# A change to a kernel

A Trainium2 kernel in raw Bass. Each change is traced through the code before it is run; then its result is given, and at the end why.

## The inputs

From the reference program:

~~~python
D_MODEL = 1024
BATCH = 1
SEQ = 512
DEPTH = 1
GRID_W = 64
CTX_LEN = 256
D_MIX = D_MODEL
GLA_WIDTH = D_MIX // 2
POOL_WIDTH = D_MIX - GLA_WIDTH
GLA_HEADS = 4
GLA_DV = GLA_WIDTH // GLA_HEADS
GLA_DK = GLA_DV // 2
GLA_QK = GLA_HEADS * GLA_DK
GATE_RANK = 16
GATE_NORMALIZER = 16.0
GLA_CHUNK = 64
POOL_GROUPS = 4
POOL_GC = POOL_WIDTH // POOL_GROUPS
POOL_WINDOWS = (2, 4, 8, 16)
N_EXPERTS = 32
TOP_K = 4
D_FF = D_MODEL
SWIGLU_LIMIT = 7.0
SWIGLU_ALPHA = 1.702
EXPERT_BLOCK = 128
N_MOD = 6
EPS = 1e-6
D_IN = 2 * GLA_QK + 2 * GLA_WIDTH + 2 * GATE_RANK + POOL_WIDTH
SPLIT_POINTS = (GLA_QK, 2 * GLA_QK, 2 * GLA_QK + GLA_WIDTH, 2 * GLA_QK + 2 * GLA_WIDTH,
                2 * GLA_QK + 2 * GLA_WIDTH + GATE_RANK, 2 * GLA_QK + 2 * GLA_WIDTH + 2 * GATE_RANK)
CHUNK = 64
D_MIX_2 = D_MODEL
N_GROUPS = 4
GW = D_MIX_2 // N_GROUPS
HEAD_DIM = 64
N_HEADS_GROUP = GW // HEAD_DIM
ATTN_LEFT_CHUNKS = 8
N_BAND = ATTN_LEFT_CHUNKS + 1
REL_CLIP = 256
NEG_INF = -1e30
def setup_inputs(seed=0):
    out = dict(first_inputs(seed))
    for name, value in second_inputs(seed + 1).items():
        if name != "x":
            out[name + "_2"] = value
    return out
def setup_inputs(seed=0):
    import zlib
    import numpy as np
    out = dict(_drawn_inputs(seed))
    spreads = {}
    factors = {'norm_mix_w': 3.553,
     'gla_norm_w': 6.421,
     'b_router': 20.713,
     'b_gu': 33.716,
     'b_down': 39.03,
     'attn_rel_bias_2': 2.909,
     'rwkv_w2_2': 4.448,
     'rwkv_a0_2': 2.799,
     'rwkv_ln_b_2': 5.35,
     'lru_ba_2': 64.0,
     'lru_bx_2': 41.637,
     'norm_mlp_w': 8.0}
    for name, (base, spread) in spreads.items():
        noise = np.random.default_rng([zlib.crc32(name.encode()), seed]).standard_normal(out[name].shape)
        drawn = base * np.exp(spread * noise) if base else spread * noise
        out[name] = __import__('jax').numpy.asarray(drawn.astype(out[name].dtype))
    for name, factor in factors.items():
        out[name] = (out[name] * factor).astype(out[name].dtype)
    return out
~~~

## The kernel

This version passes the check below. Parts that the changes do not touch are left out, as marked.

~~~python
from contextlib import ExitStack
import numpy as np
import concourse.bass as bass
from concourse import mybir
F32 = mybir.dt.float32
I32 = mybir.dt.int32
U32 = mybir.dt.uint32
BF16 = mybir.dt.bfloat16
F16 = mybir.dt.float16
ALU = mybir.AluOpType
ACT = mybir.ActivationFunctionType
AX_X = mybir.AxisListType.X
P = 128
D = 1024
KD = D // P
T = 512
TT = T // P
# ... lines 18 to 20 left out
CH = 64
# ... lines 22 to 36 left out
SLOTS = 6
# ... lines 38 to 42 left out
class Weights:
    def __init__(self, nc, top, k, a):
        self.buf = k.W
        self.jobs = []
        self.first = {}
# ... lines 48 to 64 left out
        self.slot = [home(n) for n in range(len(self.jobs))]
        self.loaded = [top.enter_context(nc.semaphore(f"weights_loaded_{s}")) for s in range(SLOTS)]
        self.used = top.enter_context(nc.semaphore("weights_used"))
    def tile(self, n):
        kk, w = self.jobs[n][1]
        s = self.slot[n]
        return self.buf[:, s * SLOT:s * SLOT + kk * w].rearrange("p (k n) -> p k n", k=kk)
# ... lines 72 to 86 left out
class Kit:
# ... lines 88 to 91 left out
    def semaphore(self, name):
        self.count += 1
        self.taken.append(self.nc.alloc_semaphore(name=f"{name}_{self.count}"))
# ... lines 95 to 103 left out
    def link(ins):
        count[0] += 1
        ins.then_inc(sem, 1)
        eng.wait_ge(sem, count[0])
    return link
def scratch(k, slot, offset, *dims):
    lo = slot * SLOT + offset
    v = k.W[:, lo:lo + int(np.prod(dims))]
    if len(dims) == 1:
        return v
    names = "abcd"[:len(dims)]
    return v.rearrange(f"p ({' '.join(names)}) -> p {' '.join(names)}", **dict(zip(names, dims)))
PROJ_POOL, PROJ_K, PROJ_Q, PROJ_V, PROJ_G, PROJ_END = 0, 4, 8, 10, 16, 20
STATE_TILES = (4, 5, 0, 3, 1, 2)
ADA_COLUMNS = (0, 2, 1, 3, 6, 7, 8, 9, 4, 5, 10, 11)
ADA_HOME = (0, 1, 2, 3) + (0,) * 8
ADA_TURN = (1, 1, 1, 1) + tuple(range(2, 10))
NO_ROW = 4 * T * 4
POOL_STEPS = sum(5 + 2 * (q + 1) for q in range(4))
def phase_first(nc, k, a, moe, ex):
    ps = k.ps
    with ExitStack() as st:
        sem = lambda n: k.semaphore(n)
        sb = lambda n, s, d=F32: st.enter_context(nc.sbuf_tensor(n, s, d))
        slot = [scratch(k, s, 0, KD, 512) for s in range(3)] + [scratch(k, 3, 2048, KD, 512)]
# ... lines 129 to 156 left out
        junk, rows, rows2, brows = late[:, 0:D], late[0:2 * KD, D:D + P], late[:, D + P:D + 2 * P], late[0:48, D + 2 * P:D + 3 * P]
        bcol, bg = sb("b_ada_cols", [P, 48]), k.high[:, 3584:4096]
        sig, narrow = sb("sigmoid_c", [P, 2 * KD]), moe.parts[:, 512:768].rearrange("p (k n) -> p k n", k=KD)
# ... lines 160 to 166 left out
        hot = late[:, 1024:1536].rearrange("p (i q e) -> p i q e", i=TT, q=TOPK)
# ... lines 168 to 172 left out
        br, base, shw, before = sb("b_router_sb", [P, E_]), sb("logit_base", [P, E_]), sb("shift_w", [P, E_]), sb("M_before", [P, 2, E_])
        selc = sb("sel_cols", [96, E_])
        r_ms, r_rt = sb("r_ms", [P, TT]), sb("r_rt", [P, TT])
        vals, idx, idxf = sb("vals", [P, TT, 8]), sb("idx", [P, TT, 8], U32), sb("idxf", [P, TT, 8])
        gaps, destf = moe.weights, sb("destf", [P, TT * TOPK])
        nb, nbi = sb("nb", [P, E_]), sb("nb_int", [P, E_], I32)
# ... lines 179 to 185 stand in the diff
        x_in = [sem(f"x_in_{i}") for i in range(NT)]
        res_in = sem("residual_in")
# ... lines 188 to 194 left out
        tr, kdone, u, sdone, sc, masked, summed = (sem(n) for n in ("kd_tr", "kd_done", "u", "s_done", "scores", "masked", "a_sum"))
# ... lines 196 to 205 left out
        gate = lambda t: ADA_COLUMNS[t] // 2 in (2, 5)
# ... lines 207 to 220 left out
        jobs = [(lambda kk, m=m: w_pool_in[:, kk, tile(m)], lambda kk: hT[:, kk, 0:T], T) for m in range(4)]
# ... lines 222 to 457 left out
        def _(pe):
# ... lines 459 to 468 left out
            def spread(t):
# ... lines 470 to 754 left out
        def _(dve):
# ... lines 756 to 1051 left out
            spread = lambda t, n: t.rearrange("p (j o) -> p j o", o=1).to_broadcast([P, t.shape[1], n])
            link(dve.tensor_tensor(lo_rows, iota[:, 0:SUB].rearrange("p (o l) -> p o l", o=1).to_broadcast([P, TT * TOPK, SUB]), spread(dlof[:], SUB), ALU.is_equal))
            dve.tensor_tensor(lo_rows, lo_rows, spread(y_of[:], SUB), ALU.mult).then_inc(lod, 1)
            for js in (slice(0, 8), slice(8, 16)):
# ... lines 1056 to 1063 stand in the diff
def constants():
    s, t = np.arange(P)[:, None], np.arange(P)[None, :]
    same = (s // CH) == (t // CH)
    upper = s < t
    ones64 = same.astype(np.float32) / CH
# ... lines 1069 to 1071 left out
    for q in range(4):
        wd = 2 << q
        lo, hi = wd // 2, wd - 1 - wd // 2
        cnt = lambda n: np.minimum(np.arange(n) + hi + 1, n) - np.maximum(np.arange(n) - lo, 0)
        inv[0, q] = (1.0 / (cnt(8)[:, None] * cnt(64)[None, :]).astype(np.float32)).reshape(T)
    return {
# ... lines 1078 to 1081 left out
        "const_ones64": ones64,
        "const_hg_masks": np.stack([(s // (2 * l) == u // (2 * l)) & (s % (2 * l) < l) & (u % (2 * l) >= l) for l in (1, 2, 4, 8, 16, 32)], 1).astype(np.int32),
        "const_solve_masks": np.stack([(s // (2 * l) == u // (2 * l)) & (s % (2 * l) < l) & (u % (2 * l) >= l) for l in (1, 2, 4, 8, 16, 32)], 1).astype(np.float32),
# ... lines 1085 to 1090 stand in the diff
        "const_sel": (np.arange(96)[:, None] % E_ == np.arange(E_)[None, :]).astype(np.float32),
    }
def program(nc, a, out):
    k = Kit(nc)
    with ExitStack() as top:
        gsb = lambda n, s, d=F32: top.enter_context(nc.sbuf_tensor(n, s, d))
        k.W = gsb("W", [P, SLOTS * SLOT])
        k.ps = [top.enter_context(nc.psum_tensor(f"ps{i}", [P, 512], F32)) for i in range(8)]
        k.ident = gsb("ident", [P, P])
# ... lines 1100 to 1105 left out
        k.y = nc.dram_tensor("moe_y", (NO_ROW + P, D // 4), F32).ap()
        with ExitStack() as moe:
            sb = lambda n, s, d=F32: moe.enter_context(nc.sbuf_tensor(n, s, d))
            k.high = sb("W_high", [P, HIGH_CHUNKS * CHUNK])
            m = Names()
# ... lines 1111 to 1117 stand in the diff
            m.sel = m.parts[0:96, 3 * D // 2:].bitcast(BF16)
            m.no_row = sb("no_row", [P, 2])
            m.x_rows, m.y_rows = sb("x_rows", [P, 256]), sb("y_rows", [P, 256])
            m.idx4, m.y_idx = sb("slot_rows", [P, MAX_SUBS + 2], I32), sb("slot_results", [P, MAX_SUBS + 2], I32)
            ex = Experts(nc, k, a)
# ... lines 1123 to 1129 left out
E_ = 32
TOPK = 4
SUB = 32
MAX_SUBS = 128
GU_CHUNKS = 8
CHUNKS = GU_CHUNKS + 4
CHUNK = 2048
FIRST_LAG = 2
HOMES = [("W", c) for c in (0, 1, 8, 10)] + [("H", 0), ("H", 1), ("T", 0), ("T", 1)] + [("W", c) for c in (11, 6, 7, 2, 3, 4, 5)] + [("H", 3), ("H", 4), ("H", 5), ("W", 9), ("H", 2), ("R", 0), ("R", 1)]
MOE_SLOTS = len(HOMES)
BY_PE = 2
ADDS = TOPK - BY_PE + 2
EARLY_COLS = (128, 256)
HIGH_CHUNKS = 6
class Experts:
    def __init__(self, nc, k, a):
        self.mem = {"W": k.W, "H": k.high, "T": k.turned, "R": k.h[:].rearrange("p a b -> p (a b)")}
# ... lines 1147 to 1149 left out
    def view(self, n):
        mem, c = HOMES[n % MOE_SLOTS]
# ... lines 1152 to 1160 left out
def phase_moe(nc, k, a, w, m, ex, hT_all):
    ps = k.ps
    with ExitStack() as st:
        sem = lambda n: k.semaphore(n)
        sb = lambda n, s, d=F32: st.enter_context(nc.sbuf_tensor(n, s, d))
# ... lines 1166 to 1168 left out
        gate, sig, up, hid = (sb(n, [P, 256]) for n in ("gate", "sig", "up", "hidden"))
        hT = sb("hidden_turned", [P, KD, SUB])
        yb, g4 = m.y_rows, sb("gate_quarters", [P, 256])
        xs_2, hT_2, yb_2 = sb("x_modulated_2", [P, KD, SUB]), sb("hidden_turned_2", [P, KD, SUB]), k.gate_rows[:, 1, 0:256]
        idx_set, x_in, x_turn, x_scaled, x_ready = (sem(n) for n in ("idx_set", "x_rows_in", "x_turn", "x_scaled", "x_ready"))
        gu_done, gated, upd, sigd, prod, hid_ready, h_ready = (sem(n) for n in ("gu_done", "gated", "up_done", "sig_done", "prod", "hid_ready", "h_ready"))
        gathers, scatters = sem("gathers"), sem("scatters")
# ... lines 1176 to 1182 stand in the diff
        ex.read = [sem(f"chunk_read_{c}") for c in range(CHUNKS)]
        combine = Combine(nc, k, st, w, m, hT_all, hid, (gate, up, sig))
        block = st.enter_context(nc.Block())
        gu_bank, down_bank, gu_bank_2, down_bank_2 = ps[0], ps[1], ps[2], ps[3]
        LAST = E_ - 1
        def quarter(v, j):
            return v.rearrange("p s (c j m) -> p s c j m", c=4, j=4)[:, :, :, j, :]
        gu_out = lambda j, bank=gu_bank: bank[SUB * j:SUB * (j + 1), :].rearrange("p (s c m) -> p s c m", s=2, c=4)
        def total(eng):
# ... lines 1192 to 1201 stand in the diff
                for n in range(e * CHUNKS + MOE_SLOTS, min((e + 1) * CHUNKS + MOE_SLOTS, E_ * CHUNKS)):
                    sp.wait_ge(ex.read[(n - MOE_SLOTS) % CHUNKS], subs)
                    ex.load(sp, n)
                if e == E_ - 1:
# ... lines 1206 to 1216 stand in the diff
            def gather(out, column, landed):
                pool.indirect_dma_start(out, None, m.xn, bass.IndirectOffsetOnAxis(ap=column, axis=0), bounds_check=4 * T - 1, oob_is_err=False).then_inc(landed, 16)
            def next_gather(u, ahead):
                before = u + (ahead - 1)
                pool.wait_ge(x_in, before * 16)
                pool.wait_ge(x_turn, u + ahead)
                pool.tensor_copy(rows_idx[:], m.idx4[:, bass.ds(u + ahead, 1)]).then_inc(idx_set, 1)
                pool.wait_ge(idx_set, before)
                pool.sem_inc(gathers, 1)
                gather(xg[:], rows_idx[:, 0:1], x_in)
            def scatter(u, held=yb[:]):
                pool.wait_ge(y_out, u * 16 + 16)
                pool.tensor_copy(to_idx[:, 0:1], m.y_idx[:, bass.ds(u, 1)]).then_inc(to_set, 1)
                pool.wait_ge(to_set, u + 1)
                pool.wait_ge(y_ready, u + 2)
                pool.sem_inc(scatters, 1)
                pool.indirect_dma_start(m.y, bass.IndirectOffsetOnAxis(ap=to_idx[:, 0:1], axis=0), held, None, bounds_check=NO_ROW - 1, oob_is_err=False).then_inc(y_out, 16)
            def scatter_pair(u):
                pool.wait_ge(y_out, u * 16 + 16)
                pool.tensor_copy(to_idx[:], m.y_idx[:, bass.ds(u, 2)]).then_inc(to_set, 2)
                for part, held in enumerate((yb[:], yb_2)):
                    pool.wait_ge(to_set, u + 1)
                    pool.wait_ge(y_ready, u + (part + 2))
                    pool.sem_inc(scatters, 1)
# ... lines 1241 to 1247 stand in the diff
            end = total(pool)
            with pool.Fori(0, start, 2) as i:
                u = pool.snap(i)
                next_gather(u, 2)
                next_gather(u, 3)
                scatter_pair(u)
            next_gather(start, 2)
            with pool.Fori(start, last_but_one) as i:
                u = pool.snap(i)
                next_gather(u, 3)
                scatter(u)
            next_gather(first, 1)
            scatter(last_but_one)
            scatter(pool.value_load(m.table[0:1, E_ + 1:E_ + 2], min_val=2 * LAST - 1, max_val=MAX_SUBS - 3))
# ... lines 1262 to 1269 stand in the diff
        @block.tensor
        def _(pe):
            def gate_up(e, u, fresh):
# ... lines 1273 to 1275 left out
                for kk in range(KD):
                    n = e * CHUNKS + kk
                    if fresh:
                        ex.wait(pe, n)
                    for j in range(4):
                        last = pe.matmul(gu_out(j), xs[:, kk, :], quarter(ex.view(n), j), start=kk == 0, stop=False)
                    last.then_inc(ex.read[kk], 1)
# ... lines 1283 to 1321 left out
            def down_pair(e, u, lag):
                pe.wait_ge(y_ready, u + 1)
                sel = m.sel[:, e * SUB:(e + 1) * SUB]
                for step in range(GU_CHUNKS // 2 + lag):
                    for rows, bank, ready, c in ((hT, down_bank, 1, step), (hT_2, down_bank_2, 2, step - lag)):
                        if 0 <= c < GU_CHUNKS // 2:
# ... lines 1328 to 1330 left out
                            if ready == 1:
                                ex.wait(pe, n)
                            for kk in (2 * c, 2 * c + 1):
                                for j in range(4):
                                    last = pe.matmul(bank[SUB * j:SUB * (j + 1), 0:256], rows[:, kk, :],
                                                     ex.view(n)[:, kk % 2, j * 256:(j + 1) * 256], start=kk == 0, stop=False)
                            last.then_inc(ex.read[GU_CHUNKS + c], 1)
                            if kk == KD - 1:
# ... lines 1339 to 1344 stand in the diff
                if e in (0, LAST):
                    if e:
                        down(e - 1, lo - 1, False)
                    with pe.Fori(lo if e else 0, hi, 2) as i:
                        u = pe.snap(i)
# ... lines 1350 to 1356 stand in the diff
                    down(e - 1, lo - 1, False)
                with pe.Fori(lo + 1, hi) as i:
# ... lines 1359 to 1362 left out
        def _(act):
            def sigmoid(u):
# ... lines 1365 to 1370 stand in the diff
            act.wait_ge(hid_ready, end)
            act.wait_ge(shares, 3)
            combine.scalar(act)
        @block.vector
        def _(dve):
            by_row = lambda t: t[:].rearrange("p (c x k) -> p c x k", c=4, k=2)
            wide = lambda i: k.modc[:, i, :, 0].rearrange("p (q o) -> p q o", o=1).to_broadcast([P, KD, SUB])
            def place_x(u, rows=xs, landed=None, held=xg):
# ... lines 1379 to 1386 left out
                dve.tensor_tensor(rows[:], xmul[:], wide(2), ALU.add).then_inc(x_ready, 1)
            dve.sem_inc(gated, 1)
            dve.sem_inc(upd, 1)
            for j in range(4):
                r = slice(SUB * j, SUB * (j + 1))
                dve.tensor_copy(g4[r, :], k.gate_rows[r, 1, 256 * j:256 * (j + 1)]).then_inc(g4_ready, 1)
            dve.wait_ge(g4_ready, 4)
            dve.tensor_reduce(share[:], m.weights[:], AX_X, ALU.add).then_inc(shares, 1)
            dve.wait_ge(shares, 1)
# ... lines 1396 to 1401 stand in the diff
                dve.tensor_scalar(up[:], gu_bank[:, 256:512], SWIGLU_LIMIT, -SWIGLU_LIMIT, ALU.min, ALU.max).then_inc(upd, 1)
                place_x(u + 1)
                dve.wait_ge(upd, u + 2)
                dve.wait_ge(gated, u + 2)
                dve.scalar_tensor_tensor(out=up[:], in0=up[:], scalar=1.0, in1=gate[:], op0=ALU.add, op1=ALU.mult).then_inc(prod, 1)
                dve.wait_ge(prod, u + 1)
                dve.wait_ge(sigd, u + 1)
                dve.tensor_tensor(hid[:].rearrange("p (c k x) -> p c x k", c=4, k=2), by_row(up), by_row(sig), ALU.mult).then_inc(hid_ready, 1)
# ... lines 1410 to 1412 left out
                dve.wait_ge(y_ready, u + 1)
                dve.transpose(hT[:].rearrange("p k t -> p (k t)"), hid[:]).then_inc(h_ready, 1)
            def result(u):
                dve.wait_ge(y_out, u * 16 + 16)
                dve.wait_ge(down_done, u + 1)
                dve.tensor_tensor(yb[:], down_bank[:, 0:256], g4[:], ALU.mult).then_inc(y_ready, 1)
# ... lines 1419 to 1431 left out
            def results(u):
                dve.wait_ge(y_out, u * 16 + 16)
                dve.wait_ge(down_done, u + 1)
                dve.tensor_tensor(yb[:], down_bank[:, 0:256], g4[:], ALU.mult).then_inc(y_ready, 1)
                dve.wait_ge(down_done, u + 2)
                dve.tensor_tensor(yb_2, down_bank_2[:, 0:256], g4[:], ALU.mult).then_inc(y_ready, 1)
            place_x(0, landed=x_first, held=yb)
            start = dve.value_load(m.table[0:1, 1:2], min_val=2, max_val=MAX_SUBS - 2)
            with dve.Fori(0, start, 2) as i:
# ... lines 1441 to 1445 left out
                results(u)
            sub_block(start, False)
            first = dve.value_load(m.table[0:1, LAST:LAST + 1], min_val=2 * LAST, max_val=MAX_SUBS - 2)
            with dve.Fori(start + 1, first) as i:
# ... lines 1450 to 1497 stand in the diff
    def keep(self, i):
        return self.k.h[:, i, :], self.gained[:, i, :], self.root[:, i, 0:1]
    def vector(self, dve):
        k, m, hT = self.k, self.m, self.hT
        ps, root, VR = k.ps, self.root, VEC["norm_mix_pre_2"]
        def add(i, q):
            dve.wait_ge(self.got[i][q], 16)
            if q > BY_PE:
# ... lines 1506 to 1512 stand in the diff
                half = k.h[:, i, 512 * s:512 * s + 512]
                dve.wait_ge(self.summed, 2 * i + s + 1)
                dve.tensor_tensor(half, ps[2 * i + s][:], half, ALU.add).then_inc(self.added, 1)
        def scales(i):
# ... lines 1517 to 1521 left out
            dve.tensor_scalar(self.diag[:, i % 2, :], k.ident[:], root[:, i, 1:2], None, ALU.mult).then_inc(self.diags, 1)
        def gain(i):
            dve.wait_ge(self.added, ADDS * (i + 1))
# ... lines 1525 to 1539 left out
    def gpsimd(self, pool):
        ms, root, eps_v = self.ms, self.root, self.eps_v
        link = linker(pool, self.vch)
        for i in range(TT):
# ... lines 1544 to 1546 left out
            pool.tensor_scalar(root[:, i, 1:2], ms[:, i, 1:2], 1.0 / D, eps_v[:, i:i + 1], ALU.mult, ALU.add).then_inc(self.means, 1)
            if i < TT - 1:
                continue
            pool.wait_ge(self.rec, i + 1)
            pool.wait_ge(self.sq, 2 * i + 2)
# ... lines 1552 to 1567 stand in the diff
                for kk in range(4):
                    last = pe.matmul(ps[2 * i + s][:, tile(kk)], self.gained[:, i, tile(4 * s + kk)], self.diag[:, i % 2, :], start=True, stop=True)
                last.then_inc(self.tr, 1)
        sums(0)
        sums(1)
        sums(2)
        def project(j, col):
            if j == 0:
                pe.wait_ge(self.ev_a, 4)
                self.w.wait(pe, first)
            for kk in range(KD):
                pe.matmul(ps[j][:, 0:T // 2], self.w.tile(first)[:, kk, col:col + P], self.hT[:, kk, 0:T // 2], start=kk == 0, stop=kk == KD - 1)
        first = self.w.first["in2"]
        turn(0)
        sums(3)
        turn(1)
        turn(2)
        project(0, EARLY_COLS[0])
        turn(3)
        project(1, EARLY_COLS[1])
    def scalar(self, act):
        k, ms, root, hT = self.k, self.ms, self.root, self.hT
        ps, VR, tile = k.ps, VEC["norm_mix_pre_2"], lambda i: slice(i * P, (i + 1) * P)
        def squares(i):
            act.wait_ge(self.added, ADDS * (i + 1))
            act.activation(self.junk, k.h[:, i, :], ACT.Square, accum_out=ms[:, i, 0:1]).then_inc(self.sq, 1)
            act.wait_ge(self.sq, 2 * i + 1)
            act.wait_ge(self.gains, i + 1)
            act.activation(self.junk, self.gained[:, i, :], ACT.Square, accum_out=ms[:, i, 1:2]).then_inc(self.sq, 1)
            act.wait_ge(self.sq, 2 * i + 2)
        def roots(i):
            act.wait_ge(self.means, i + 1)
            act.activation(root[:, i, :], root[:, i, :], ACT.Sqrt).then_inc(self.sd, 1)
        def turned(i, s):
            act.wait_ge(self.tr, 2 * i + s + 1)
            for kk in range(4 * s, 4 * s + 4):
                last = act.activation(hT[:, kk, tile(i)], ps[2 * i + s][:, tile(kk % 4)], ACT.Copy, scale=k.vec[:, VR + kk:VR + kk + 1])
            last.then_inc(self.ev_a, 1)
        def keep(i):
            out, gained, scale = self.keep(i)
            act.wait_ge(self.rec, i + 1)
            act.activation(out, gained, ACT.Copy, scale=scale).then_inc(self.kept, 1)
        def route(i):
            for q in range(BY_PE):
                act.activation(self.route[i % 3][:, q, :], k.ident[:], ACT.Copy, scale=self.m.weights[:, i, q:q + 1]).then_inc(self.routes, 1)
        for i in range(3):
            route(i)
        squares(0)
        act.wait_ge(self.summed, 2)
        route(3)
        roots(0)
        for i in range(1, TT - 1):
            squares(i)
            turned(i - 1, 0)
            roots(i)
            turned(i - 1, 1)
            keep(i - 1)
        squares(TT - 1)
        roots(TT - 1)
        turned(TT - 2, 0)
        keep(TT - 2)
        turned(TT - 1, 0)
        act.wait_ge(self.kept, TT - 1)
        act.wait_ge(self.ev_a, 2 * TT - 2)
# ... lines 1632 to 1639 left out
class Mix:
    def __init__(self, nc, k, stack, room, mixT, hT):
        sb = lambda n, s, d=F32: stack.enter_context(nc.sbuf_tensor(n, s, d))
        at = KD * T
# ... lines 1644 to 1646 left out
        self.lo = room[:, at + 20 * T:at + 21 * T]
# ... lines 1648 to 1653 left out
        W = lambda slot, i: scratch(k, slot, 1024 * i, 2, T)
        M = [mixT[:, 2 * i:2 * i + 2, :] for i in range(4)]
        G = [k.gate_rows[:, i, :].rearrange("p (m t) -> p m t", m=2) for i in range(2)]
        X = [W(2, i) for i in range(4)]
# ... lines 1658 to 1675 left out
        self.LT, self.TT, self.Lak, self.T = (pairs(W(5, i)) for i in range(4))
# ... lines 1677 to 1688 left out
def phase_mix_first(nc, k, a, w, hT, x):
    ps = k.ps
    L = w.first["in2"]
    jobs = []
    def feat(tile, col, dst):
        jobs.append((L + tile, lambda kk: w.tile(L + tile)[:, kk, col:col + P], lambda kk: hT[:, kk, :], T, dst))
    def tok(tile, col, dst):
        for i in range(TT):
            jobs.append((L + tile, lambda kk, i=i: hT[:, kk, i * P:(i + 1) * P], lambda kk: w.tile(L + tile)[:, kk, col:col + 256], 256, dst[:, i, :]))
# ... lines 1698 to 1711 left out
    with ExitStack() as st:
        sem = lambda n: k.semaphore(n)
        sb = lambda n, s, d=F32: st.enter_context(nc.sbuf_tensor(n, s, d))
# ... lines 1715 to 1938 left out
        def _(dve):
# ... lines 1940 to 2068 left out
            def place(j):
                for par in range(2):
                    dve.wait_ge(lev, 2 * j + par + 1)
                    src = ps[4 + 2 * (j % 2) + par][:].rearrange("p (q t) -> p q t", t=CH)
                    if j == 0:
                        dve.tensor_tensor(par_heads(x.A, par), src, x.eye[:, :].rearrange("p (o t) -> p o t", o=1).to_broadcast([P, 8, CH]), ALU.mult).then_inc(cp, 1)
                    else:
                        dve.copy_predicated(par_heads(x.A, par), masks[:, j - 1:j, :].to_broadcast([P, 8, CH]), src).then_inc(cp, 1)
# ... lines 2077 to 2104 left out
def phase_mix_second(nc, k, a, w, x, hT, room, hid):
    ps = k.ps
    LV = 6
    O2 = w.first["out2"]
    with ExitStack() as st:
        sem = lambda n: k.semaphore(n)
        sb = lambda n, s, d=F32: st.enter_context(nc.sbuf_tensor(n, s, d))
# ... lines 2112 to 2126 left out
        up = Up(nc, k, w, st, hT, hid, out2)
# ... lines 2128 to 2167 left out
        def _(pe):
# ... lines 2169 to 2277 left out
            for c in range(2):
                for i in range(TT):
                    n = 2 * i + c
                    for h in range(4):
                        rows, col = halfs[h % 2], (h // 2) * 256 + i * CH
# ... lines 2283 to 2588 left out
class PostNorm:
    def __init__(self, nc, k, st, tag, wrow, room):
        sem = lambda n: k.semaphore(n + tag)
        sb = lambda n, s, d=F32: st.enter_context(nc.sbuf_tensor(n + tag, s, d))
# ... lines 2593 to 2595 left out
        self.w_in, self.sq, self.vch, self.summed, self.sd, self.done = (sem(n) for n in ("post_w_in", "post_sq", "post_vch", "post_sum", "post_sd", "post_done"))
    def sync(self, sp):
        sp.dma_start(self.w.rearrange("p a b -> p (a b)"), self.wrow.rearrange("(o d) -> o d", o=1).to_broadcast([P, D])).then_inc(self.w_in, 16)
    def scalar(self, act, i, mm):
        for s in range(2):
            act.wait_ge(mm, 2 * i + s + 1)
            act.activation(self.junk, self.k.ps[2 * i + s][:], ACT.Square, accum_out=self.ms[:, i, s:s + 1]).then_inc(self.sq, 1)
            act.wait_ge(self.sq, 2 * i + s + 1)
        act.wait_ge(self.summed, i + 1)
        act.activation(self.rt[:, i:i + 1], self.rt[:, i:i + 1], ACT.Sqrt, scale=1.0 / D).then_inc(self.sd, 1)
# ... lines 2606 to 2621 left out
class Out2:
    EARLY = (2, 3, 6, 7, 0, 1)
    LATE = (4, 5)
    def __init__(self, nc, k, a, w, st, mixT, hT, room):
        sem = lambda n: k.semaphore(n)
        sb = lambda n, s, d=F32: st.enter_context(nc.sbuf_tensor(n, s, d))
# ... lines 2628 to 2645 left out
    def end(self, pe, i, half):
# ... lines 2647 to 2649 left out
    def tensor(self, pe, up):
        self.end(pe, 0, 0)
        self.end(pe, 0, 1)
        self.end(pe, 1, 0)
        self.end(pe, 1, 1)
        for i in (2, 3):
            for half in range(2):
                self.begin(pe, i, half)
                self.end(pe, i, half)
                if i == 2:
                    self.turn(pe, half)
                else:
                    pe.wait_ge(self.mm, 2 * i + half + 1)
                    pe.sem_inc(self.w.used, 1)
        self.turn(pe, 2)
        up.begin(pe)
        self.turn(pe, 3)
    def scalar(self, act):
        for i in range(TT):
            self.post.scalar(act, i, self.mm)
            for s in range(2):
                act.wait_ge(self.post.done, 2 * i + s + 1)
                act.activation(self.junk[:, 0:512], self.k.h[:, i, s * 512:(s + 1) * 512], ACT.Square, accum_out=self.ms[:, i, s:s + 1]).then_inc(self.hsq, 1)
                act.wait_ge(self.hsq, 2 * i + s + 1)
            act.wait_ge(self.hsum, i + 1)
            act.activation(self.rt[:, i:i + 1], self.rt[:, i:i + 1], ACT.Sqrt, scale=1.0 / D).then_inc(self.hroot, 1)
# ... lines 2676 to 2701 left out
class Up:
    UNITS = 16
    ORDER = (1, 2, 5, 6, 7, 3, 4)
# ... lines 2705 to 2707 left out
    def __init__(self, nc, k, w, st, hT, hid, out2):
        sem = lambda n: k.semaphore(n)
        sb = lambda n, s, d=F32: st.enter_context(nc.sbuf_tensor(n, s, d))
# ... lines 2711 to 2714 left out
        self.lo, self.hi = lo, hi = slice(0, 256), slice(256, 512)
# ... lines 2716 to 2745 left out
    def tensor(self, pe):
        for n in range(self.UNITS):
            j = n // 2
            if n >= 2:
                if n % 2 == 0:
                    self.w.wait(pe, self.L + j)
                pe.wait_ge(self.mixed, self.at_sum(n - 2, "c21"))
                self.multiply(pe, n, 1)
                self.multiply(pe, n, 2)
            for p in (5, 6, 7, 3, 4):
                if n == 0 and p >= 4:
                    pe.wait_ge(self.tform, {5: 1, 6: 2, 7: 3, 4: 4}[p])
                if n % 2 == 0 and p != 4:
                    pe.wait_ge(self.sform, 4 * j + {5: 1, 6: 2, 7: 3, 3: 4}[p])
                self.multiply(pe, n, p)
            if n % 2 == 1:
                pe.wait_ge(self.product, 7 * n + 7)
                pe.sem_inc(self.w.used, 1)
    def scalar(self, act):
        for n in range(self.UNITS):
            act.wait_ge(self.product, self.written(n, 1))
            if n >= 2:
                act.wait_ge(self.sqd, self.at_block(n - 2, "c21"))
            act.activation(self.U[:, n % 2, 0, :], self.bank(n, 1), ACT.Copy).then_inc(self.kept, 1)
# ... lines 2770 to 2784 left out
    def vector(self, dve):
        lo, hi = self.lo, self.hi
# ... lines 2787 to 2821 left out
def phase_mlp_down(nc, k, a, w, hid, hT, out):
    ps = k.ps
    L = w.first["mlp2"]
    STEPS = 2 * DOWN_CHUNKS
    FIRST = (1, 2, 5, 6, 7, 3, 4)
    LAST = (1, 2, 6, 5, 3, 7, 4)
    FORMED = {5: 2, 6: 4, 7: 6, 3: 7, 4: 8}
    BANK = ({1: 0, 2: 1, 3: 2, 4: 3, 5: 4, 6: 5, 7: 6}, {1: 7, 2: 0, 5: 1, 6: 5, 7: 2, 3: 4, 4: 6})
    with ExitStack() as st:
        sem = lambda n: k.semaphore(n)
        sb = lambda n, s, d=F32: st.enter_context(nc.sbuf_tensor(n, s, d))
# ... lines 2833 to 2840 left out
        sq, summed, root, recd, scaled, added = (sem(n) for n in ("post_sq", "post_sum", "post_root", "post_rec", "post_scaled", "post_added"))
# ... lines 2842 to 2846 left out
        def left(s):
            i, c = divmod(s, DOWN_CHUNKS)
            lo, hi = slice(2 * c, 2 * c + 2), slice(16 + 2 * c, 18 + 2 * c)
# ... lines 2850 to 2993 left out
def build(nc, inputs):
# ... lines 2995 to 3005 left out
    out = nc.dram_tensor("out_0", (1, T, D), F32, kind="ExternalOutput").ap()
    program(nc, a, out)
    return arrays
# ... lines 3009 to 3014 stand in the diff
~~~

## The check

Each version is built for the chip and then run in the instruction-level simulator with its race detector on. The run must end, and the outputs must be finite and agree with the reference within bounds. A version can fail by a data race, a semaphore race, a deadlock, NaN or inf, wrong values, a read of memory that it has not written, or a refusal by the build. The simulator fills memory that was never written with NaN and refuses most reads of bytes that still belong to an earlier tile. The race detector takes semaphore waits and drains, with what follows from them, as order. Queue order serves between TensorE's matmuls and transposes, except in the row-tile case below; on another engine it does not order a compute instruction's write after an earlier compute instruction's read, whatever the distance. It also counts as data races, when nothing orders them, two engines on one PSUM bank and 32-partition quadrant, reads included; two matmuls from different row tiles of one tiling mode into one bank and quadrant; and two Pool instructions in which different Q7 cores both read or both write the same 16 partitions, the cores being counted from each operand's start partition. A wait on an engine's compute instruction covers its earlier compute instructions. Most reads of SBUF or PSUM bytes last written under another tensor's name are refused, padding included.

## Change 1, to the kernel above

~~~diff
--- before.py
+++ after.py
@@ -179,7 +179,7 @@
         dest_i = sb("dest", [P, TT * TOPK], I32)
         dlo, dhi = (sb(n, [P, TT * TOPK], I32) for n in ("dest_lo", "dest_hi"))
         dlof, dhif = (sb(n, [P, TT * TOPK]) for n in ("dest_lo_f", "dest_hi_f"))
-        tabf, one_row = sb("tabf", [P, E_ + 3]), sb("one_row", [P, E_])
+        tabf, one_row = sb("tabf", [P, E_ + 4]), sb("one_row", [P, E_])
         c_in, vec_in, vec_in_2, gk_in, const_in, r_in, v_in, inv_in, bg_in = (sem(n) for n in (
             "c_in", "vec_in", "vec_in_2", "w_gk_in", "const_in", "w_r_in", "w_v_in", "pool_inv_in", "b_gate_in"))
         slot_in, pool_in = [sem(f"slot_in_{s}") for s in range(4)], [sem(f"w_pool_in_{p}") for p in range(4)]
@@ -1056,8 +1056,10 @@
                 dve.tensor_tensor(hi_hot[:, js, :], iota[:].rearrange("p (o n) -> p o n", o=1).to_broadcast([P, 8, MAX_SUBS]), spread(dhif[:, js], MAX_SUBS), ALU.is_equal).then_inc(hid, 1)
             dve.tensor_tensor(gaps[:], vals[:, :, 0:TOPK], vals[:, :, 0:1].to_broadcast([P, TT, TOPK]), ALU.subtract).then_inc(gapd, 1)
             dve.tensor_scalar(tabf[:, E_ + 1:E_ + 2], tabf[:, E_ - 1:E_], -1.0, None, ALU.add)
-            link(dve.tensor_scalar(tabf[:, E_ + 2:E_ + 3], tabf[:, E_ - 1:E_], -2.0, None, ALU.add))
+            dve.tensor_scalar(tabf[:, E_ + 2:E_ + 3], tabf[:, E_ - 1:E_], -2.0, None, ALU.add)
+            link(dve.tensor_scalar(tabf[:, E_ + 3:E_ + 4], tabf[:, E_:E_ + 1], -2.0, None, ALU.add))
             dve.tensor_copy(moe.table[:], tabf[0:1, :]).then_inc(tab, 1)
+            dve.tensor_copy(moe.hot_last[:], hot[:, :, :, E_ - 1])
             dve.wait_ge(slot_mm, 1)
             link(dve.tensor_scalar(moe.y_idx[:, 0:MAX_SUBS], ps[2][:, 0:MAX_SUBS], moe.no_row[:, 0:1], None, ALU.add))
             dve.tensor_scalar(moe.idx4[:, 0:MAX_SUBS], moe.y_idx[:, 0:MAX_SUBS], NO_ROW + 4 * T - 1, None, ALU.bitwise_and).then_inc(idx_ready, 1)
@@ -1085,6 +1087,7 @@
         "const_eye64": (s == u).astype(np.float32),
         "const_tri64": np.stack([s < u, s <= u], 1).astype(np.float32),
         "const_upper": upper.astype(np.float32),
+        "const_token_row": np.arange(T, dtype=np.float32)[None, :],
         "const_iota": np.arange(MAX_SUBS, dtype=np.float32)[None, :],
         "const_result_rows": (4.0 * (np.arange(P)[:, None, None] + P * np.arange(TT)[None, :, None]) + 4 * T * np.arange(TOPK) - NO_ROW).astype(np.float32).reshape(P, TT * TOPK),
         "const_no_row": np.stack([NO_ROW + np.arange(P) // SUB, 4 * (np.arange(P) % SUB)], 1).astype(np.float32),
@@ -1111,7 +1114,8 @@
             m.xn = nc.dram_tensor("moe_xn", (T * 4, 256), F32).ap()
             m.y = k.y
             m.h = nc.dram_tensor("moe_h", (T, D), F32).ap()
-            m.table = sb("sub_table", [1, E_ + 3], I32)
+            m.table = sb("sub_table", [1, E_ + 4], I32)
+            m.hot_last = sb("chose_last", [P, TT, TOPK])
             m.weights = sb("route_w", [P, TT, TOPK])
             m.parts = sb("bias_and_sel", [P, 3 * D // 2 + E_ * SUB // 2])
             m.bias = m.parts[0:96, 0:3 * D // 2].bitcast(BF16)
@@ -1176,7 +1180,9 @@
         down_done, y_ready, y_out, g4_ready = (sem(n) for n in ("down_done", "y_ready", "y_rows_out", "gate_quarters"))
         to_idx = sb("to_idx", [P, 2], I32)
         to_set = sem("to_idx_set")
-        w_one = sb("first_signal", [1, 1])
+        own, own_idx, own_tok = sb("last_slots", [P, 2, T]), sb("last_results", [P, 2], I32), sb("last_tokens", [P, 4])
+        own_i, own_w, own_wq = sb("last_tokens_i", [P, 2], I32), sb("last_weights", [P, TT]), sb("last_weights_q", [P, TT, TOPK])
+        own_set, own_row, own_diag, own_mm, own_done, y_zero = (sem(n) for n in ("last_set", "token_row_in", "last_diagonals", "last_spread", "last_ready", "zero_rows_out"))
         x_first = sem("first_x_rows_in")
         share, shares = sb("exp_sums", [P, TT]), sem("route_shares")
         gain_in = sem("final_gain_in")
@@ -1192,10 +1198,11 @@
             return eng.value_load(m.table[0:1, E_:E_ + 1], min_val=2 * E_, max_val=MAX_SUBS - 2)
         @block.sync
         def _(sp):
-            first_in = w.first["in2"]
             sp.wait_ge(x_first, 16)
             for n in range(18, MOE_SLOTS):
                 ex.load(sp, n)
+            all_but_last = sp.value_load(m.table[0:1, E_ + 3:E_ + 4], min_val=2 * LAST, max_val=MAX_SUBS - 4)
+            sp.dma_start(own[:, 1, :], a["const_token_row"].to_broadcast([P, T])).then_inc(own_row, 16)
             sp.dma_start(k.gate_rows[:, 0, :], a["final_norm_w"].rearrange("(o d) -> o d", o=1).to_broadcast([P, D])).then_inc(gain_in, 16)
             for e in range(E_):
                 subs = sp.value_load(m.table[0:1, e + 1:e + 2], min_val=2 * e + 2, max_val=MAX_SUBS - 2)
@@ -1206,11 +1213,10 @@
                     for p in (MOE_SLOTS - 2, MOE_SLOTS - 1):
                         last = max(q for q in range(E_ * CHUNKS) if q % MOE_SLOTS == p)
                         sp.wait_ge(ex.read[last % CHUNKS], subs)
-                    combine.load_h(sp)
-                    sp.dma_start(w.tile(first_in), w.jobs[first_in][0]).then_inc(w.loaded[w.slot[first_in]], 16)
             sp.wait_ge(gain_in, 16)
-            end = total(sp)
-            sp.wait_ge(y_out, end * 16 + 16)
+            sp.wait_ge(y_zero, 16)
+            sp.wait_ge(y_out, all_but_last * 16 + 16)
+            sp.wait_ge(ex.read[4], subs)
             combine.sync(sp)
         @block.gpsimd
         def _(pool):
@@ -1241,7 +1247,9 @@
                     pool.indirect_dma_start(m.y, bass.IndirectOffsetOnAxis(ap=to_idx[:, part:part + 1], axis=0), held, None, bounds_check=NO_ROW - 1, oob_is_err=False).then_inc(y_out, 16)
             gather(yb[:], m.idx4[:, 0:1], x_first)
             gather(xg[:], m.idx4[:, 1:2], x_in)
-            pool.dma_start(w_one[:], a["const_no_row"][0:1, 0:1]).then_inc(y_out, 16)
+            pool.wait_ge(own_set, 3)
+            pool.indirect_dma_start(m.y, bass.IndirectOffsetOnAxis(ap=own_idx[:, 0:1], axis=0), sig[:], None, bounds_check=NO_ROW - 1, oob_is_err=False).then_inc(y_out, 16)
+            pool.indirect_dma_start(m.y, bass.IndirectOffsetOnAxis(ap=own_idx[:, 1:2], axis=0), sig[:], None, bounds_check=NO_ROW - 1, oob_is_err=False).then_inc(y_zero, 16)
             start = pool.value_load(m.table[0:1, 1:2], min_val=2, max_val=T // SUB)
             first = pool.value_load(m.table[0:1, LAST:LAST + 1], min_val=2 * LAST, max_val=MAX_SUBS - 2)
             last_but_one = pool.value_load(m.table[0:1, E_ + 2:E_ + 3], min_val=2 * LAST - 2, max_val=MAX_SUBS - 4)
@@ -1262,8 +1270,8 @@
             with pool.Fori(first, end, 2) as i:
                 u = pool.snap(i)
                 next_gather(u, 2)
+                next_gather(u, 3)
                 scatter_pair(u)
-                next_gather(u, 3)
             pool.wait_ge(x_in, end * 16 + 16)
             pool.sem_inc(gathers, 1)
             combine.gpsimd(pool)
@@ -1339,6 +1347,10 @@
                                 for j in range(4):
                                     last = pe.matmul(bank[SUB * j:SUB * (j + 1), 0:256], sel, m.bias[:, 2 * D + j * 256:2 * D + (j + 1) * 256], start=False, stop=True)
                                 last.then_inc(down_done, 1)
+            pe.wait_ge(own_diag, 5)
+            for i in range(TT):
+                spread = pe.matmul(ps[4][:, i * P:(i + 1) * P], gate[:, 0:P], own[:, 0, i * P:(i + 1) * P], start=True, stop=True)
+            spread.then_inc(own_mm, 1)
             for e in range(E_):
                 lo = pe.value_load(m.table[0:1, e:e + 1], min_val=2 * e, max_val=MAX_SUBS - 2)
                 hi = pe.value_load(m.table[0:1, e + 1:e + 2], min_val=2 * e + 2, max_val=MAX_SUBS - 2)
@@ -1350,7 +1362,8 @@
                         gate_up_pair(e, u, 0 if e else FIRST_LAG)
                         down_pair(e, u, 2 if e else 4)
                     if e:
-                        combine.tensor(pe)
+                        pe.wait_ge(own_done, 2)
+                        combine.tensor(pe, own, (yb, yb_2), y_ready, hi)
                     continue
                 gate_up(e, lo, True)
                 if e > 1:
@@ -1365,6 +1378,8 @@
                 act.wait_ge(gated, u + 2)
                 act.activation(sig[:], gate[:], ACT.Sigmoid, scale=1.702).then_inc(sigd, 1)
             act.sem_inc(y_ready, 1)
+            act.wait_ge(y_out, 16)
+            act.wait_ge(y_zero, 16)
             end = total(act)
             with act.Fori(0, end) as i:
                 sigmoid(act.snap(i))
@@ -1396,6 +1411,25 @@
             dve.reciprocal(share[:], share[:]).then_inc(shares, 1)
             dve.wait_ge(shares, 2)
             dve.tensor_tensor(m.weights[:], m.weights[:], share[:].rearrange("p (i o) -> p i o", o=1).to_broadcast([P, TT, TOPK]), ALU.mult).then_inc(shares, 1)
+            dve.wait_ge(shares, 3)
+            dve.memset(sig[:], 0.0).then_inc(own_set, 1)
+            last_pair = dve.value_load(m.table[0:1, E_ + 3:E_ + 4], min_val=2 * LAST, max_val=MAX_SUBS - 4)
+            dve.tensor_copy(own_idx[:], m.y_idx[:, bass.ds(last_pair, 2)]).then_inc(own_set, 1)
+            dve.wait_ge(own_set, 2)
+            dve.tensor_scalar(m.y_idx[:, bass.ds(last_pair, 2)], own_idx[:], NO_ROW, None, ALU.bitwise_or).then_inc(own_set, 1)
+            dve.tensor_tensor(own_wq[:], m.hot_last[:], m.weights[:], ALU.mult).then_inc(shares, 1)
+            dve.wait_ge(shares, 4)
+            dve.tensor_reduce(own_w[:], own_wq[:], AX_X, ALU.add).then_inc(shares, 1)
+            dve.memset(gate[:, 0:P], 1.0).then_inc(own_diag, 1)
+            dve.wait_ge(shares, 5)
+            for i in range(TT):
+                dve.tensor_scalar(own[:, 0, i * P:(i + 1) * P], k.ident[:], own_w[:, i:i + 1], None, ALU.mult).then_inc(own_diag, 1)
+            dve.tensor_scalar(own_i[:], own_idx[:], 4 * T - 1, 2, ALU.bitwise_and, ALU.arith_shift_right).then_inc(shares, 1)
+            dve.tensor_scalar(own_tok[:, 2:4], own_idx[:], NO_ROW, 4096.0, ALU.is_ge, ALU.mult).then_inc(shares, 1)
+            dve.wait_ge(shares, 7)
+            dve.tensor_copy(own_tok[:, 0:2], own_i[:]).then_inc(shares, 1)
+            dve.wait_ge(shares, 8)
+            dve.tensor_tensor(own_tok[:, 0:2], own_tok[:, 0:2], own_tok[:, 2:4], ALU.add).then_inc(shares, 1)
             def sub_block(u, after):
                 dve.wait_ge(gu_done, u + 1)
                 dve.tensor_scalar(gate[:], gu_bank[:, 0:256], SWIGLU_LIMIT, None, ALU.min).then_inc(gated, 1)
@@ -1450,48 +1484,55 @@
                 sub_block(dve.snap(i), True)
             place_x(first + 1, xs_2)
             result(dve.value_load(m.table[0:1, E_ + 1:E_ + 2], min_val=2 * LAST - 1, max_val=MAX_SUBS - 3))
+            dve.wait_ge(shares, 9)
+            dve.wait_ge(own_mm, 1)
+            dve.wait_ge(own_row, 16)
+            for c in range(2):
+                dve.scalar_tensor_tensor(out=own[:, c, :], in0=own[:, 1, :], scalar=own_tok[:, c:c + 1], in1=ps[4][:], op0=ALU.is_equal, op1=ALU.mult).then_inc(own_done, 1)
             end = total(dve)
             with dve.Fori(first, end, 2) as i:
                 u = dve.snap(i)
                 hidden(u, u, gu_bank, hT)
                 hidden(u, u + 1, gu_bank_2, hT_2)
-                results(u)
                 place_x(u + 2)
                 place_x(u + 3, xs_2)
+                results(u)
             dve.wait_ge(gain_in, 16)
             dve.wait_ge(shares, 3)
             combine.vector(dve)
 class Combine:
-    ORDER = (3, 2, 4, 5)
+    PLANES = (("W", 7), ("W", 9), ("H", 3), ("H", 4), ("H", 5), ("W", 4), ("W", 5), ("W", 8))
+    ORDER = ((4, 0), (5, 0), (2, 1), (1, 4), (3, 4))
     def __init__(self, nc, k, st, w, m, hT, spare, routes):
         sem = lambda n: k.semaphore(n)
         sb = lambda n, s, d=F32: st.enter_context(nc.sbuf_tensor(n, s, d))
         self.k, self.w, self.m, self.hT = k, w, m, hT
-        self.rows = [scratch(k, w.slot[w.first["in2"] + c], 0, TOPK, D) for c in self.ORDER]
+        place = lambda mem, c: {"W": k.W, "H": k.high}[mem][:, c * CHUNK:(c + 1) * CHUNK].rearrange("p (q n) -> p q n", q=2)
+        self.rows = [[place(*self.PLANES[2 * i + q // 2])[:, q % 2, :] for q in range(TOPK)] for i in range(TT)]
         self.gained = k.high[:, 0:TT * D].rearrange("p (i n) -> p i n", i=TT)
         self.fw, self.junk = k.gate_rows[:, 0, :], k.high[:, TT * D:(TT + 1) * D]
         self.ms, self.root, self.eps_v = sb("c_ms", [P, TT, 2]), sb("c_root", [P, TT, 2]), sb("c_eps_v", [P, TT])
         self.diag = spare[:].rearrange("p (b n) -> p b n", b=2)
         self.route = [b[:].rearrange("p (q n) -> p q n", q=BY_PE) for b in routes]
-        self.routes, self.summed = sem("route_diagonals"), sem("planes_summed")
+        self.routes, self.summed, self.down_read = sem("route_diagonals"), sem("planes_summed"), sem("last_pieces_read")
         self.h_in = [sem(f"h_back_{i}") for i in range(TT)]
         self.got = [[sem(f"got_{i}_{q}") for q in range(TOPK)] for i in range(TT)]
         self.added, self.gains, self.vch, self.sq, self.means, self.sd, self.rec, self.diags, self.tr, self.ev_a, self.ev_v, self.kept, self.kept_p = (sem(n) for n in (
             "added", "gained", "vch", "c_sq", "c_means", "c_sd", "c_rec", "c_diags", "c_tr", "c_ev_a", "c_ev_v", "x_kept", "x_kept_p"))
-    def load_h(self, sp):
-        for i in range(TT):
-            sp.dma_start(self.k.h[:, i, :], self.m.h[i * P:(i + 1) * P, :]).then_inc(self.h_in[i], 16)
     def sync(self, sp):
         w, m = self.w, self.m
         for i in range(TT):
+            sp.dma_start(self.k.h[:, i, :], m.h[i * P:(i + 1) * P, :]).then_inc(self.h_in[i], 16)
             for q in range(TOPK):
                 lo = q * 4 * T + i * 4 * P
-                sp.dma_start(self.rows[i][:, q, :], m.y[lo:lo + 4 * P, :].rearrange("(t q) c -> t (q c)", q=4)).then_inc(self.got[i][q], 16)
-        n = w.first["in2"] + 1
+                sp.dma_start(self.rows[i][q], m.y[lo:lo + 4 * P, :].rearrange("(t q) c -> t (q c)", q=4)).then_inc(self.got[i][q], 16)
+        n = w.first["in2"]
         sp.dma_start(w.tile(n), w.jobs[n][0]).then_inc(w.loaded[w.slot[n]], 16)
-        for i, c in enumerate(self.ORDER):
+        sp.wait_ge(self.down_read, 1)
+        for c, tiles in self.ORDER:
             n = w.first["in2"] + c
-            sp.wait_ge(self.added, ADDS * (i + 1))
+            if tiles:
+                sp.wait_ge(self.added, ADDS * tiles)
             sp.dma_start(w.tile(n), w.jobs[n][0]).then_inc(w.loaded[w.slot[n]], 16)
     def gain(self, i):
         return self.gained[:, i, :], self.k.h[:, i, :], self.fw
@@ -1506,7 +1547,7 @@
                 dve.wait_ge(self.added, i * ADDS + q - BY_PE)
             else:
                 dve.wait_ge(self.h_in[i], 16)
-            dve.scalar_tensor_tensor(out=k.h[:, i, :], in0=self.rows[i][:, q, :], scalar=m.weights[:, i, q:q + 1], in1=k.h[:, i, :], op0=ALU.mult, op1=ALU.add).then_inc(self.added, 1)
+            dve.scalar_tensor_tensor(out=k.h[:, i, :], in0=self.rows[i][q], scalar=m.weights[:, i, q:q + 1], in1=k.h[:, i, :], op0=ALU.mult, op1=ALU.add).then_inc(self.added, 1)
         def add_sums(i):
             dve.wait_ge(self.added, i * ADDS + TOPK - BY_PE)
             for s in range(2):
@@ -1552,16 +1593,22 @@
             out, gained, scale = self.keep(i)
             pool.tensor_scalar(out, gained, scale, None, ALU.mult).then_inc(self.kept_p, 1)
         pool.wait_ge(self.kept_p, 1)
-    def tensor(self, pe):
+    def tensor(self, pe, own, y, y_ready, end):
         ps, tile = self.k.ps, lambda i: slice(i * P, (i + 1) * P)
+        pe.wait_ge(y_ready, end + 1)
+        pe.sem_inc(self.down_read, 1)
         def sums(i):
             pe.wait_ge(self.routes, BY_PE * (i + 1))
             for q in range(BY_PE):
                 pe.wait_ge(self.got[i][q], 16)
                 for s in range(2):
-                    last = pe.matmul(ps[2 * i + s][:], self.route[i % 3][:, q, :], self.rows[i][:, q, 512 * s:512 * s + 512], start=q == 0, stop=q == BY_PE - 1)
-                    if q == BY_PE - 1:
-                        last.then_inc(self.summed, 1)
+                    pe.matmul(ps[2 * i + s][:], self.route[i % 3][:, q, :], self.rows[i][q][:, 512 * s:512 * s + 512], start=q == 0, stop=False)
+            for s in range(2):
+                for j in (2 * s, 2 * s + 1):
+                    r = slice(SUB * j, SUB * (j + 1))
+                    for c in range(2):
+                        last = pe.matmul(ps[2 * i + s][:, 256 * (j % 2):256 * (j % 2) + 256], own[r, c, tile(i)], y[c][r, :], start=False, stop=c == 1 and j % 2 == 1)
+                last.then_inc(self.summed, 1)
         def turn(i):
             pe.wait_ge(self.diags, i + 1)
             for s in range(2):
@@ -3009,6 +3056,6 @@
 def kernel(**inputs):
     import concourse.bacc as bacc
     from concourse.bass_utils import run_bass_kernel_spmd
-    nc = bacc.Bacc("TRN2", target_bir_lowering=False, num_devices=1)
+    nc = bacc.Bacc("TRN2", target_bir_lowering=False, num_devices=1, dynamic_dma_scratch_size=8192)
     arrays = build(nc, inputs)
     return run_bass_kernel_spmd(nc, [arrays], core_ids=[0]).results[0]["out_0"]
~~~

### Trace

1. Hunks in order.
- `tabf` and `m.table` grow from E_+3 to E_+4 columns. Column 35 becomes total−2. `moe.hot_last` is filled from `hot`.
- New constant `const_token_row`.
- New tiles `own` [P,2,512], `own_idx`, `own_tok`, `own_i`, `own_w`, `own_wq`. New semaphores `own_set`, `own_row`, `own_diag`, `own_mm`, `own_done`, `y_zero`. `w_one` is removed.
- SP loads the token row into `own[:,1,:]`. `load_h` and the early `first_in` load move into `combine.sync`. The `y_out` wait drops to all_but_last*16+16.
- Pool issues two zero scatters from `sig`, and the last loop runs both gathers before `scatter_pair`.
- PE does a 4-matmul spread into `ps[4]` and hands `own`, `yb`, `yb_2` to `combine.tensor`.
- ACT waits on `y_out` and `y_zero`.
- DVE prepares weights, diagonals and token numbers, then turns `own` into two selection matrices. `place_x` now precedes `results`.
- Combine: `rows` become eight chunk planes, `down_read` is added, the `ORDER` pairs are new, and `sums` gains matmuls of K=32.
- DMA scratch is set to 8192.

2. Table column. `link(dve.tensor_scalar(tabf[:, E_ + 3:E_ + 4], tabf[:, E_:E_ + 1], -2.0 ...))` is followed by the copy to `moe.table`. The link's wait covers the earlier writes on DVE. With total = 64, column 35 is 62 = 2*LAST, which meets min_val. Closed.

3. Zero rows. `own_set` runs as follows: memset of `sig` 1, copy of `y_idx` 2, wait 2, OR with 8192 3. The pool waits for 3, so `sig` and `own_idx` are both ready. Valid rows are below NO_ROW = 8192. After the OR every row of the last pair is at least 8192, so `bounds_check=NO_ROW - 1` drops it. Can ACT overwrite `sig` under the zero scatters? ACT waits for `y_out` ≥ 16 and `y_zero` ≥ 16 first. Each of the two DMAs has its own semaphore at that point. Closed.

4. Scatter counts. The first zero scatter gives `y_out` 16, as `w_one` did. Scatter u waits u*16+16, so one is in flight at a time. SP waits (end−2)*16+16, which scatter end−3 completes. The last two write nothing within bounds, so reading `m.y` early is meant. `act.wait_ge(shares, 3)` still holds with `shares` climbing to 9.

5. Last-loop order. Pool for pair u: gather u+2 needs `x_turn` u+2, and gather u+3 needs `x_turn` u+3. DVE now runs `place_x(u + 2)` before `results(u)`, so `x_turn` u+3 does not depend on the scatters. `results(u)` waits on `y_out`, which comes from earlier scatters. No cycle appears in the printed lines.

6. Spread. `gate[:, 0:P]` is set to ones (`own_diag` 1), and four diagonals bring `own_diag` to 5. PE waits for 5. The product gives w[t] on every partition in `ps[4]`. Four matmuls with start=True share the bank, but each is complete alone and the clear touches bits, not data. DVE rewrites `gate` only after `gu_done`, which is raised by a later PE instruction, so that is ordered. PE's next use of `ps[4]`, in `sums(2)`, follows `pe.wait_ge(own_done, 2)`. Closed.

7. Selection matrices:
`for c in range(2): dve.scalar_tensor_tensor(out=own[:, c, :], in0=own[:, 1, :], scalar=own_tok[:, c:c + 1], in1=ps[4][:], ...)`.
- c=0 reads `own[:,1,:]` and writes `own[:,0,:]`. The write follows the PE read through `own_mm`, and the read follows the DMA through `own_row` 16.
- c=1 reads and writes `own[:,1,:]`.

Is anything between c=0's read and c=1's write of those bytes? Each instruction increments `own_done`, but DVE never waits on it between them, and there is no drain. By the check, queue order on VectorE does not order a write after an earlier read. The pair is therefore unordered: a data race. The values would probably be right in a strict FIFO, since c=1's element writes trail. One SBUF and one PSUM tensor is a legal operand pair.

8. The K=32 matmuls in `sums`:
`for j in (2 * s, 2 * s + 1): r = slice(SUB * j, SUB * (j + 1))`, then
`pe.matmul(ps[2 * i + s][:, 256 * (j % 2):...], own[r, c, tile(i)], y[c][r, :], start=False, ...)`.
For i=0, s=0: j=0 uses partitions 0–31 as the contraction rows, which is row tile 0. j=1 uses 32–63, which is row tile 32. Both have M=128, so both write all four quadrants, and both target bank `ps[0]`, in columns 0–255 and 256–511. For s=1 the row tiles are 64 and 96 and the bank is `ps[1]`. At the last trip, i=3, the banks are `ps[6]` and `ps[7]` with the same tiles.

Do disjoint columns save it? The Trainium skill's PSUM page says different row tiles may not access one bank at the same time, and measured two such TensorE writes into one bank and quadrant as a `PSUM_COLLISION`. The conflict is by bank and quadrant, not by column.

Does PE queue order save it? The check excepts row tiles from it. Between the last j=0 matmul and the first j=1 matmul the printed loop has no wait. Only the final matmul of each s increments `summed`, and PE does not wait on that. This is a race on every schedule, from the first `sums(0)`.

9. Arithmetic of the same sums. Partition 32j+l of `yb` holds quarter j of slot l. Columns 256*(j%2) of bank 2i+s with j=2s or 2s+1 are that quarter of the token row. `own_tok` = (row & 2047) >> 2, plus 4096 for empty slots, so it never matches a token. The q=0 matmul with start=True covers all 512 columns, so the additions accumulate. The values are as intended.

10. Lifetime of `yb`. PE waits `y_ready` ≥ end+1: one from ACT plus end results. After that nothing printed writes `yb` or `yb_2`. Closed.

11. Plane memory and ring slots. Whether the eight chunks in `PLANES` are free when loaded rests on `ex.read` waits whose slot arithmetic is partly left out. SP waits `ex.read[4]`, and `down_read` guards the later tiles. Space: `own` adds 4096 B and the small tiles little, against a smaller DMA scratch. The total cannot be formed. No illegal operand is visible.

12. Weighing. Two faults are certain and of one kind. DVE's second `scalar_tensor_tensor` overwrites bytes its predecessor reads with no wait (step 7), and it comes earlier in the run. The row-tile matmuls share banks with nothing between j and j+1 (step 8). No build refusal or deadlock was found ahead of them. The forecast is that the race detector stops this version with a data race.

Verdict before the run: it fails with a data race (chance of passing: 5 in 100).

### Result

The version failed with a data race.

~~~text
PsumBankConflict: PSUM bank conflict (core 0): PE WRITE(ps0) and the earlier PE WRITE(ps0) both use PSUM bank 0, partitions 0-31, and nothing orders them: the earlier instruction is PE instruction #6955 and engine PE is only synchronized with PE instructions through #6949. PSUM collision: two Tensor Engine matmuls from different row tiles (stationary operands at SBUF partitions 0 and 32, tiling mode 32x128) write the same PSUM bank quadrant (partitions 0-127 and 0-127) without ordering. The PE array runs different row tiles of one tiling mode concurrently; on trn2 this is NRT error 1004 (PSUM_COLLISION) at 4 or more fp32 columns per matmul and silently wrong sums at 1-2 columns.
Prior Instruction I-10060 :  PE Matmult out=[dt.float32@ps0_set:[[512, 128], [1, 256]]] in=[dt.float32@gate_rows_set+1024:[[2048, 32], [1, 256]], dt.float32@last_slots_set+512:[[1024, 32], [1, 128]]] start_tensor_calc=False stop_tensor_calc=False tile_size=(32, 128) tile_position=(0, 0) 
Current Instruction I-10061 :  PE Matmult out=[dt.float32@ps0_set+256:[[512, 128], [1, 256]]] in=[dt.float32@y_rows_set+8192:[[256, 32], [1, 256]], dt.float32@last_slots_set+32768:[[1024, 32], [1, 128]]] start_tensor_calc=False stop_tensor_calc=False tile_size=(32, 128) tile_position=(32, 0) 
~~~

## Trying a fix

Step 8 found this: I-10060 is the `j=0`, `c=1` matmul at position (0, 0), I-10061 the `j=1`, `c=0` one at (32, 0), both in bank 0. PE needs a completion wait between the row tiles. Step 7's unwaited overwrite of `own[:, 1, :]` needs one too.

~~~diff
--- before.py
+++ after.py
@@ -1490,4 +1490,5 @@
             for c in range(2):
                 dve.scalar_tensor_tensor(out=own[:, c, :], in0=own[:, 1, :], scalar=own_tok[:, c:c + 1], in1=ps[4][:], op0=ALU.is_equal, op1=ALU.mult).then_inc(own_done, 1)
+                dve.wait_ge(own_done, c + 1)
             end = total(dve)
             with dve.Fori(first, end, 2) as i:
@@ -1516,4 +1517,5 @@
         self.route = [b[:].rearrange("p (q n) -> p q n", q=BY_PE) for b in routes]
         self.routes, self.summed, self.down_read = sem("route_diagonals"), sem("planes_summed"), sem("last_pieces_read")
+        self.row_tile = sem("row_tile_summed")
         self.h_in = [sem(f"h_back_{i}") for i in range(TT)]
         self.got = [[sem(f"got_{i}_{q}") for q in range(TOPK)] for i in range(TT)]
@@ -1609,4 +1611,7 @@
                     for c in range(2):
                         last = pe.matmul(ps[2 * i + s][:, 256 * (j % 2):256 * (j % 2) + 256], own[r, c, tile(i)], y[c][r, :], start=False, stop=c == 1 and j % 2 == 1)
+                    if j % 2 == 0:
+                        last.then_inc(self.row_tile, 1)
+                        pe.wait_ge(self.row_tile, 2 * i + s + 1)
                 last.then_inc(self.summed, 1)
         def turn(i):
~~~

`sums` runs for i = 0 to 3 in order, so `row_tile` reaches exactly 2i+s+1 before each odd `j` starts, and `summed` keeps its counts. Both DVE instructions are ordered by `own_done`. Neither wait depends on another engine, so no new cycle arises. One more semaphore is needed. The main risk is a fault hidden so far, likely in the plane loads of step 11 or the half bank whose matmuls never set `stop`. Chance of passing: 70 in 100.

The patched version passed the check.

The run confirms the pass in simulator and build, not on a chip. The `row_tile` wait cures the collision, giving up any overlap of the two row tiles in a bank. The `own_done` wait is what the check's rule on a write after an earlier read asks for, but no run showed it to be needed: PE passed `own_done` 2 before the failing matmuls, and the detector reported nothing there. No run tested that hunk alone.

## Why change 1 failed

The deciding rule, in the check and in the Trainium skill's PSUM page, is that different row tiles of one tiling mode must not write one bank and quadrant unordered. Before the change `sums` contracted all 128 partitions in every matmul, so its writes to a bank shared one row tile and queue order was enough. A chip would be harmed: the skill measured error 1004 at 4 or more fp32 columns, and each of these matmuls has 256.

The trace in hindsight. The forecast was right. Step 8 decided it, and holds.

Step 7 applies the check's rule as printed, but the run does not bear out its "a data race", which step 12 calls certain. PE passes `own_done` 2, raised by those two instructions, before it reaches `sums`, and the detector reported nothing there. The message does not show why. The patched version adds a wait there, so its pass does not test the point.

Step 4 is false where it says "one is in flight at a time": `scatter_pair` waits on `y_out` once and issues two. Its count, (end−2)*16+16 met by scatter end−3, is right.

Step 11 rested partly on left-out lines; the pass of the patched version, which leaves the planes and their loads as they were, answers its plane and space doubts in the simulator and build.

To carry over. When a change adds matmuls that contract fewer than 128 partitions, list each one's row tile and output bank; matmuls from two row tiles of one tiling mode into one bank and quadrant need a wait or a drain between them, whatever their columns.
